# A change to a kernel

A Trainium2 kernel in raw Bass. Each change is traced through the code before it is run; then its result is given, and at the end why.

## The inputs

From the reference program:

~~~python
D_MODEL = 2048
BATCH = 1
SEQ = 256
DEPTH = 2
MEM_LEN = 256
HEAD_DIM = 128
N_MIX_HEADS = 12
N_MEM_HEADS = 4
MIX_WIDTH = N_MIX_HEADS * HEAD_DIM
MEM_WIDTH = N_MEM_HEADS * HEAD_DIM
CAT_WIDTH = MIX_WIDTH + MEM_WIDTH
Q_LORA = 512
KV_LORA = 512
QK_NOPE = 128
QK_ROPE = 64
V_HEAD = HEAD_DIM
ROPE_THETA = 10000.0
Q_BLOCK = 128
MLA_MIX_IN = Q_LORA + KV_LORA + QK_ROPE
MLA_IN = MLA_MIX_IN + MEM_WIDTH
CONV_WIDTH = 4
CHUNK = 64
GDN_MIX_IN = 4 * MIX_WIDTH + 2 * N_MIX_HEADS
GDN_IN = GDN_MIX_IN + MEM_WIDTH
D_FF = 4 * D_MODEL
ALPHA = (2 * DEPTH) ** 0.25
BETA_INIT = (8 * DEPTH) ** -0.25
N_MLA = (DEPTH + 1) // 2
N_GDN = DEPTH // 2
LN_EPS = 1e-5
RMS_EPS = 1e-6
kernel_name = "hybrid_mla_gdn_deepnorm_memory"
_drawn_inputs = setup_inputs
def setup_inputs(seed: int = 0) -> dict:
    key = jax.random.key(seed)
    ks = jax.random.split(key, 24)
    f32 = jnp.float32
    nrm = lambda k, shape, scale: jax.random.normal(k, shape, f32) * scale
    gain = lambda k, shape: 1.0 + 0.02 * jax.random.normal(k, shape, f32)
    offset = jax.random.randint(ks[2], (BATCH, 1), 0, 1024, dtype=jnp.int32)
    positions = (offset + jnp.arange(SEQ, dtype=jnp.int32)[None, :]).astype(jnp.int32)
    dt = jnp.exp(jax.random.uniform(ks[11], (N_GDN, N_MIX_HEADS), f32, np.log(1e-3), np.log(1e-1)))
    return {
        "x": jax.random.normal(ks[0], (BATCH, SEQ, D_MODEL), f32),
        "mem": jax.random.normal(ks[1], (BATCH, MEM_LEN, D_MODEL), f32),
        "positions": positions,
        "mla_w_in": nrm(ks[3], (N_MLA, D_MODEL, MLA_IN), D_MODEL ** -0.5),
        "mla_q_norm": gain(ks[4], (N_MLA, Q_LORA)),
        "mla_w_uq": nrm(ks[5], (N_MLA, Q_LORA, N_MIX_HEADS * (QK_NOPE + QK_ROPE)), Q_LORA ** -0.5),
        "mla_kv_norm": gain(ks[6], (N_MLA, KV_LORA)),
        "mla_w_ukv": nrm(ks[7], (N_MLA, KV_LORA, N_MIX_HEADS * (QK_NOPE + V_HEAD)), KV_LORA ** -0.5),
        "gdn_w_in": nrm(ks[8], (N_GDN, D_MODEL, GDN_IN), D_MODEL ** -0.5),
        "gdn_conv": nrm(ks[9], (N_GDN, CONV_WIDTH, 3 * MIX_WIDTH), CONV_WIDTH ** -0.5),
        "gdn_a_log": jnp.log(jax.random.uniform(ks[10], (N_GDN, N_MIX_HEADS), f32, 1.0, 16.0)),
        "gdn_dt_bias": dt + jnp.log(-jnp.expm1(-dt)),
        "gdn_o_norm": gain(ks[12], (N_GDN, HEAD_DIM)),
        "mem_w_kv": nrm(ks[13], (DEPTH, D_MODEL, 2 * MEM_WIDTH), D_MODEL ** -0.5),
        "w_out": nrm(ks[14], (DEPTH, CAT_WIDTH, D_MODEL), CAT_WIDTH ** -0.5 * BETA_INIT),
        "ln1_g": gain(ks[15], (DEPTH, D_MODEL)),
        "ln1_b": nrm(ks[16], (DEPTH, D_MODEL), 0.02),
        "mlp_w1": nrm(ks[17], (DEPTH, D_MODEL, D_FF), D_MODEL ** -0.5),
        "mlp_w2": nrm(ks[18], (DEPTH, D_FF, D_MODEL), D_FF ** -0.5 * BETA_INIT),
        "ln2_g": gain(ks[19], (DEPTH, D_MODEL)),
        "ln2_b": nrm(ks[20], (DEPTH, D_MODEL), 0.02),
    }
def setup_inputs(seed=0):
    import zlib
    import numpy as np
    out = dict(_drawn_inputs(seed))
    spreads = {}
    factors = {'mla_q_norm': 8.0,
     'mla_kv_norm': 8.0,
     'gdn_o_norm': 29.021,
     'mem': 3.629,
     'mem_w_kv': 3.543}
    for name, (base, spread) in spreads.items():
        noise = np.random.default_rng([zlib.crc32(name.encode()), seed]).standard_normal(out[name].shape)
        drawn = base * np.exp(spread * noise) if base else spread * noise
        out[name] = __import__('jax').numpy.asarray(drawn.astype(out[name].dtype))
    for name, factor in factors.items():
        out[name] = (out[name] * factor).astype(out[name].dtype)
    return out
~~~

## The kernel

This version passes the check below. Parts that the changes do not touch are left out, as marked.

~~~python
from contextlib import ExitStack
import numpy as np
import concourse.bass as bass
from concourse import mybir
F32 = mybir.dt.float32
F32R = mybir.dt.float32r
BF16 = mybir.dt.bfloat16
I32 = mybir.dt.int32
ACT = mybir.ActivationFunctionType
ALU = mybir.AluOpType
AX = mybir.AxisListType
P = 128
D = 2048
S = 256
TT = S // P
KT = D // P
NH = 12
NM = 4
MIXW = NH * P
LORA = 512
ROPE = 64
HR = ROPE // 2
QKD = P + ROPE
FF = 4 * D
DEPTH = 2
ALPHA = (2 * DEPTH) ** 0.25
LN_EPS = 1e-5
# ... lines 28 to 33 left out
CK = 2
CN = 512
PANEL = KT // CK
GROUPS = FF // D
UP = D // CN
GCH = 2 * UP * PANEL
# ... lines 40 to 49 left out
STAGES = [
# ... lines 51 to 57 left out
TURNS = [("mem0", 8), ("x", 8), ("cq", 2), ("ckv", 2), ("ln1_0", 8), ("mem1", 8), ("ln2_0", 8),
# ... lines 59 to 65 left out
PANEL_AT, PANELS = positions([(n, p) for n, p, _ in STAGES])
CHUNK_AT, CHUNKS = positions([(n, p * c) for n, p, c in STAGES])
TURN_AT, NTURNS = positions(TURNS)
# ... lines 69 to 85 left out
    b.xh, o = at("xh", [P, KT, S], F32R, o)
    b.xl, o = at("xl", [P, KT, S], F32R, o)
    h_region = o
    b.hh, o = at("hh", [P, KT, S], F32R, o)
    b.hl, o = at("hl", [P, KT, S], F32R, o)
# ... lines 91 to 95 left out
    b.vcol, o = at("vcol", [P, 3, P], F32, o)
    b.stats, o = at("stats", [P, TT, 4, 6], F32, o)
    b.mv, o = at("mv", [P, TT, 2], F32, o)
    b.rs, o = at("rs", [P, TT], F32, o)
    b.nmr, o = at("nmr", [P, TT], F32, o)
    b.mhalf, o = at("mhalf", [P, 16], F32, o)
# ... lines 102 to 104 left out
    b.xf, o = at("xf", [P, 2, 2 * S], F32, o)
# ... lines 106 to 132 left out
    b.kt, o = at("kt", quad, F32, o)
# ... lines 134 to 176 left out
    b.gb, o = at("gb", [P, 2, D], F32, o)
    return b
class Semaphores:
    def __init__(self, signal):
# ... lines 181 to 187 left out
        self.panel_free = signal("panel_free")
# ... lines 189 to 193 left out
        self.gb_in = signal("gb_in")
# ... lines 195 to 199 left out
        self.turned = signal("turned")
        self.turn_f = signal("turn_f")
        self.turn_hi = signal("turn_hi")
        self.turn_lo = signal("turn_lo")
        self.z_ready = signal("z_ready")
        self.z_sum = signal("z_sum")
        self.pool_step = signal("pool_step")
        self.dve_step = signal("dve_step")
        self.act_step = signal("act_step")
        self.stats_in = signal("stats_in")
# ... lines 210 to 215 stand in the diff
        self.fin = signal("fin")
        self.c_sum = signal("c_sum")
# ... lines 218 to 298 left out
def build(nc, x, mem, positions_, mla_w_in, mla_q_norm, mla_w_uq, mla_kv_norm, mla_w_ukv, gdn_w_in, gdn_conv,
          gdn_a_log, gdn_dt_bias, gdn_o_norm, mem_w_kv, w_out, ln1_g, ln1_b, mlp_w1, mlp_w2, ln2_g, ln2_b, out):
    with ExitStack() as ctx:
        b = place(nc)
        sem = Semaphores(lambda name: ctx.enter_context(nc.semaphore(name)))
        panel_ps = [ctx.enter_context(nc.psum_tensor(f"panel{i}", [P, 2, 512], F32)) for i in range(2)]
        turn_ps = [ctx.enter_context(nc.psum_tensor(f"turn{i}", [P, 512], F32)) for i in range(2)]
# ... lines 306 to 311 left out
        def norm_cols(which, l):
            return {"g1": 0, "b1": 32, "g2": 64, "b2": 96}[which] + 16 * l
        def vcol(tile, c):
            return b.vcol[:, tile, c:c + 1]
        @block.sync
        def _(sp):
# ... lines 318 to 330 left out
            def heads_of(w, kt, width, h0, nh, lo, hi):
                out_ = []
                for k in range(CK):
                    src = w[(kt + k) * P:(kt + k + 1) * P, :].rearrange("p (h c) -> p h c", c=width)[:, h0:h0 + nh, lo:hi]
# ... lines 335 to 341 left out
            def mlp(l, name):
                c0 = CHUNK_AT[name]
                with sp.Fori(0, GROUPS) as g:
                    for u in range(UP):
                        for ci in range(PANEL):
                            load(c0 + u * PANEL + ci,
                                 [(lambda slot: b.raw[:, slot],
                                   mlp_w1[l, ci * CK * P:(ci + 1) * CK * P, bass.ds(g * D + u * CN, CN)]
                                   .rearrange("(t p) n -> p t n", p=P))], g * GCH)
                    for u in range(UP):
                        for ci in range(PANEL):
                            load(c0 + (UP + u) * PANEL + ci,
                                 [(lambda slot: b.raw[:, slot],
                                   mlp_w2[l, bass.ds(g * D + ci * CK * P, CK * P), u * CN:(u + 1) * CN]
                                   .rearrange("(t p) n -> p t n", p=P))], g * GCH)
# ... lines 357 to 368 left out
            for u in range(UP):
                if u == 2:
                    sp.wait_ge(sem.o_lo, NH + NM)
                    gain_rows(ln1_g[0:1, :], ln1_b[0:1, :])
# ... lines 373 to 379 stand in the diff
            load(CHUNK_AT["ab"], [(lambda slot: b.raw[:, slot].rearrange("p t (k c) -> p (t k) c", c=ROPE),
                                   gdn_w_in[0, :, GDN_AB:GDN_AB + ROPE].rearrange("(t p) n -> p t n", p=P))])
# ... lines 382 to 385 left out
            for u in range(UP):
                if u == 2:
                    sp.wait_ge(sem.o_lo, NH + 2 * NM)
# ... lines 389 to 395 stand in the diff
                    sp.wait_ge(sem.fin, 2 * j + t + 1)
                    c = slice(j * CN, (j + 1) * CN)
                    sp.dma_start(out[0, t * P:(t + 1) * P, c], b.z[:, t, c]).then_inc(sem.out_done, 16)
            sp.wait_ge(sem.out_done, 16 * 8)
        @block.tensor
        def _(pe):
            def panel_t(p, c0, chunks, ah, al, ready, off=0, poff=0, part=None):
                ps = panel_ps[p % 2]
                first, after = part or (0, chunks)
                if p >= 2 and first == 0:
                    pe.wait_ge(sem.panel_free, poff + (p - 1))
                for ci in range(first, after):
                    c = c0 + ci
                    slot = c % NSPLIT
                    pe.wait_ge(sem.lo_ready, off + (c + 1))
                    ready(ci)
                    for j in range(4):
                        o = ps[:, j // 2, (j % 2) * S:(j % 2 + 1) * S]
                        cols = slice(j * P, (j + 1) * P)
                        for k in range(CK):
                            kt = ci * CK + k
                            start = ci == 0 and k == 0 and j % 2 == 0
                            stop = ci == chunks - 1 and k == CK - 1
                            nc.tensor.matmul(o, b.whi[:, slot, k, cols], ah[:, kt, :], start=start, stop=False,
                                             skip_group_check=True)
                            nc.tensor.matmul(o, b.whi[:, slot, k, cols], al[:, kt, :], start=False, stop=False,
                                             skip_group_check=True)
# ... lines 423 to 429 stand in the diff
                    pe.wait_ge(sem.panel_free, poff + (p - 1))
                for ci in range(first, after):
                    c = c0 + ci
                    slot = c % NSPLIT
                    pe.wait_ge(sem.lo_ready, off + (c + 1))
                    ready(ci)
                    hi = b.whi[:, slot].rearrange("p t (k c) -> p (t k) c", c=CN * CK // ck)
                    lo = b.wlo[:, slot].rearrange("p t (k c) -> p (t k) c", c=CN * CK // ck)
                    for t in range(TT):
                        for k in range(ck):
                            kt = ci * ck + k
                            toks = slice(t * P, (t + 1) * P)
                            start = ci == 0 and k == 0
                            stop = ci == chunks - 1 and k == ck - 1
                            nc.tensor.matmul(ps[:, t, 0:n], ah[:, kt, toks], hi[:, k, 0:n], start=start, stop=False)
# ... lines 445 to 454 stand in the diff
                        last = nc.tensor.transpose(turn_ps[g % 2][:, (i * TT + t) * P:(i * TT + t + 1) * P],
                                                   src[:, t, kt * P:(kt + 1) * P], b.ident[:, :])
                last.then_inc(sem.turned, 1)
            def after_turn(name, per=CK):
                return lambda ci: pe.wait_ge(sem.turn_lo, TURN_AT[name] + (ci + 1) * per // 2)
# ... lines 460 to 510 left out
            def scores(n, causal, q, k, rope):
                ps = turn_ps[n % 2]
# ... lines 513 to 560 left out
            pe.wait_ge(sem.panel_free, PANEL_AT["out0"])
            mem_heads = [dict(causal=False, q=b.qm[:, h, :], k=b.km[:, h, :], rope=None,
                              v=lambda kb, h=h: b.vm[:, kb, h * P:(h + 1) * P]) for h in range(NM)]
            attention(0, [dict(causal=True, q=b.qn[:, h, :], k=b.kn[:, h, :], rope=(ROPE * (h % 2), h // 2),
# ... lines 565 to 579 stand in the diff
                    mlp_group(l, name, turned, g)
            def mlp_group(l, name, turned, g, done=0):
                p0, c0 = PANEL_AT[name], CHUNK_AT[name]
                off, poff = g * GCH, g * 2 * UP
                for u in range(UP):
                    panel_t(p0 + u, c0 + u * PANEL, PANEL, b.xh, b.xl, after_turn(turned), off, poff,
                            part=(done if u == 0 else 0, PANEL))
# ... lines 587 to 593 stand in the diff
                for i in (2 * k, 2 * k + 1):
                    turn(TURN_AT["mem1"] + i, b.mrow, 2 * i)
                panel_t(PANEL_AT["memk1"], CHUNK_AT["memk1"], PANEL, b.hh, b.hl, after_turn("mem1"), part=(k, k + 1))
# ... lines 597 to 603 stand in the diff
            def conv_turns(g, i):
                p = PANEL_AT[f"q{g}"] + i
# ... lines 606 to 617 left out
            def beside(g, i0, n=1):
                for i in range(i0, i0 + n):
                    if i < PANEL:
                        panel_r(PANEL_AT[f"z{g}"], CHUNK_AT[f"z{g}"], PANEL, b.xh, b.xl, after_turn("ln2_0"),
                                part=(i, i + 1))
# ... lines 623 to 752 left out
            pe.wait_ge(sem.turn_lo, TURN_AT["ln1_1"])
            pe.wait_ge(sem.panel_free, PANEL_AT["out1"])
# ... lines 755 to 762 stand in the diff
                slot = c % NRAW
                uses = chunk_uses(slot, c)
                act.wait_ge(sem.raw_ready[slot], off * (32 // NRAW) + 32 * uses)
                if c >= NSPLIT:
                    act.wait_ge(sem.chunk_used, off + (c - NSPLIT + 1))
                nc.scalar.activation(b.whi[:, c % NSPLIT], b.raw[:, slot], ACT.Copy).then_inc(sem.hi_ready, 1)
            fed = [0]
            def feed(k):
                for _ in range(k):
                    if fed[0] < CHUNKS:
                        split(fed[0])
                        fed[0] += 1
            def panel_end(name, i=0, off=0):
                chunks = {n: c for n, _, c in STAGES}[name]
                c = CHUNK_AT[name] + (i + 1) * chunks
                act.wait_ge(sem.chunk_used, off + c)
            def banks(name, i=0):
                return panel_ps[(PANEL_AT[name] + i) % 2]
            def split_turn(g, dst, kt):
                act.wait_ge(sem.turn_f, g + 1)
                nc.scalar.activation(dst[:, kt:kt + 2, :].rearrange("p k s -> p (k s)"), b.xf[:, g % 2, :],
                                     ACT.Copy).then_inc(sem.turn_hi, 1)
# ... lines 785 to 864 left out
            def exps(n):
# ... lines 866 to 868 left out
                for t in range(TT):
                    last = nc.scalar.activation(b.prob[:, n % 2, t, :], turn_ps[n % 2][:, t * S:(t + 1) * S], ACT.Exp,
                                                bias=b.mx[:, n % 2, t:t + 1], accum_out=b.sums[:, n % 2, t:t + 1])
# ... lines 872 to 878 left out
            def head_hi(n):
                act.wait_ge(sem.o_done, n + 1)
                nc.scalar.activation(b.hh[:, n if n < KT else n - NM, :], o_ps[:, 0:S], ACT.Copy).then_inc(sem.o_hi, 1)
# ... lines 882 to 888 left out
                        head_hi(i - 3)
# ... lines 890 to 908 stand in the diff
                    splits = PANEL - NSPLIT if last_group and u == 2 * UP - 1 else PANEL
                    for j in range(splits if u >= UP else PANEL - 1):
                        split(c0 + NSPLIT + u * PANEL + j, off)
                    if u >= UP:
                        continue
                    panel_end(name, u, off)
                    m = UP * GROUPS * l + u
                    if u >= 2:
                        act.wait_ge(sem.hid_lo, g * UP + (m - 1))
                    for j in range(2):
                        last = nc.scalar.activation(b.relu[:, u % 2, j * CN:(j + 1) * CN], banks(name, u)[:, j, :],
                                                    ACT.Relu)
                    last.then_inc(sem.panel_free, 1)
                    split(c0 + NSPLIT + u * PANEL + PANEL - 1, off)
                    act.wait_ge(sem.sq_done, g * UP + (m + 1))
                    nc.scalar.activation(b.hh[:, 4 * u:4 * u + 4, :].rearrange("p k s -> p (k s)"),
                                         b.relu[:, u % 2, :], ACT.Copy).then_inc(sem.hid_hi, 1)
            def mlp(l, name, last):
                with act.Fori(0, GROUPS - last) as g:
# ... lines 928 to 934 stand in the diff
            for k in range(8):
# ... lines 936 to 950 stand in the diff
                last = nc.scalar.activation(b.vm[:, t, :], banks("memv1")[:, t, :], ACT.Copy)
            last.then_inc(sem.panel_free, 1)
# ... lines 953 to 956 left out
            last.then_inc(sem.panel_free, 1)
# ... lines 958 to 999 left out
            def bank_out(dst, t, ps, then, scale=1.0):
                nc.scalar.activation(dst[:, t].rearrange("p h c -> p (h c)"), ps[t][:, :], ACT.Copy,
                                     scale=scale).then_inc(then, 1)
            side_ps = [pt_ps, o_ps]
            def gdn(g):
# ... lines 1005 to 1023 left out
                for l in range(LEVELS):
                    for t in range(TT):
# ... lines 1026 to 1029 left out
                        bank_out(b.ys, t, turn_ps, sem.a_y)
                    if l:
                        feed(1)
                for t in range(TT):
                    act.wait_ge(sem.p_w, n0 + t + 1)
                    bank_out(b.wt, t, turn_ps, sem.a_w, scale=-1.0)
# ... lines 1036 to 1042 left out
                                         ACT.Copy).then_inc(sem.a_o, 1)
                feed(1)
# ... lines 1045 to 1051 stand in the diff
                conv(g, 0)
                feed(PANEL - 1 - early)
# ... lines 1054 to 1059 left out
                conv(g, 2)
                gdn(g)
# ... lines 1062 to 1068 stand in the diff
        @block.vector
        def _(dve):
            steps = [0]
            def link(ins):
                steps[0] += 1
                ins.then_inc(sem.dve_step, 1)
                dve.wait_ge(sem.dve_step, steps[0])
            def split(c, off=0):
                dve.wait_ge(sem.hi_ready, off + (c + 1))
                nc.vector.tensor_tensor(b.wlo[:, c % NSPLIT], b.raw[:, c % NRAW], b.whi[:, c % NSPLIT].bitcast(F32),
                                        ALU.subtract).then_inc(sem.lo_ready, 1)
            fed = [0]
            def feed(k):
                for _ in range(k):
                    if fed[0] < CHUNKS:
                        split(fed[0])
                        fed[0] += 1
            def turn_out(g, kt, gain=None, bias=None):
                dve.wait_ge(sem.turned, g + 1)
                if g >= 2:
                    dve.wait_ge(sem.turn_lo, g - 1)
                if gain is None:
                    nc.vector.tensor_copy(b.xf[:, g % 2, :], turn_ps[g % 2][:, :]).then_inc(sem.turn_f, 1)
                    return
                for i in range(2):
                    c = slice(i * S, (i + 1) * S)
                    if bias is None:
                        last = nc.vector.tensor_scalar(b.xf[:, g % 2, c], turn_ps[g % 2][:, c], gain(kt + i), None,
                                                       ALU.mult)
                    else:
                        last = nc.vector.tensor_scalar(b.xf[:, g % 2, c], turn_ps[g % 2][:, c], gain(kt + i),
                                                       bias(kt + i), ALU.mult, ALU.add)
                last.then_inc(sem.turn_f, 1)
# ... lines 1102 to 1174 left out
            def head_lo(n):
                dve.wait_ge(sem.o_hi, n + 1)
                kt = n if n < KT else n - NM
                nc.vector.tensor_tensor(b.hl[:, kt, :], o_ps[:, 0:S], b.hh[:, kt, :].bitcast(F32),
                                        ALU.subtract).then_inc(sem.o_lo, 1)
            def attention(n0, n):
                for i in range(n0, n0 + n + 3):
                    if i < n0 + n:
                        maxima(i)
                    if n0 <= i - 1 < n0 + n:
# ... lines 1185 to 1254 stand in the diff
            a_rows, b_rows = b.arow[:, :, 0:NH], b.arow[:, :, NH:2 * NH]
            g0, g1 = b.gt[:, 0], b.gt[:, 1]
            link(nc.vector.tensor_tensor(a_rows, a_rows, b.dtb[:, :].unsqueeze(1).to_broadcast((P, TT, NH)), ALU.add))
            link(nc.vector.tensor_scalar(g0, a_rows, -1.0, None, ALU.mult))
            link(nc.vector.tensor_tensor(g0, g0, a_rows, ALU.min))
            nc.vector.tensor_scalar(g1, b_rows, -1.0, None, ALU.mult).then_inc(sem.g_raw, 1)
# ... lines 1261 to 1266 left out
            nc.vector.tensor_scalar(b.glog[:, :, :], g0, -1.0, None, ALU.mult).then_inc(sem.gates_set, 1)
# ... lines 1268 to 1274 left out
            def conv(g, i):
# ... lines 1276 to 1278 left out
                for j in range(TAPS - 1):
                    shift = TAPS - 1 - j
                    for h in range(GH):
                        blk = i * NH + g * GH + h
                        ps = panel_ps[p % 2][:, h // 2, h % 2 * S:(h % 2 + 1) * S]
# ... lines 1284 to 1317 left out
            def gdn(g):
# ... lines 1319 to 1368 left out
                for j in range(NC):
# ... lines 1370 to 1389 left out
                    if j == 0:
                        nc.vector.tensor_copy(nxt, turn_ps[1][:, :]).then_inc(sem.d_s, 1)
                    else:
                        dve.wait_ge(sem.pool_s, g * (NC - 2) + j)
                        nc.vector.tensor_tensor(nxt, turn_ps[1][:, :], b.st[:, 2].rearrange("p h c -> p (h c)"),
                                                ALU.add).then_inc(sem.d_s, 1)
# ... lines 1396 to 1399 left out
                nc.vector.tensor_reduce(b.ss[:, 2, :], heads(b.nt), AX.X, ALU.add).then_inc(sem.o_ss, 1)
                feed(1)
                dve.wait_ge(sem.o_rs, g + 1)
                link(times(b.orow[:, :, :, :], b.orow[:, :, :, :], factor(2)))
                times(flat(b.orow), flat(b.orow), flat(b.zr)).then_inc(sem.or_set, 1)
# ... lines 1405 to 1411 stand in the diff
                feed(early)
                conv(g, 0)
# ... lines 1414 to 1418 left out
                unit_rows(g)
                feed(2)
# ... lines 1421 to 1441 stand in the diff
        @block.gpsimd
        def _(pool):
            steps = [0]
            def link(ins):
                steps[0] += 1
                ins.then_inc(sem.pool_step, 1)
                pool.wait_ge(sem.pool_step, steps[0])
            for m in (b.ident, b.identb):
# ... lines 1450 to 1452 left out
                if m is b.ident:
                    nc.gpsimd.engine_nop().then_inc(sem.const_set, 1)
# ... lines 1455 to 1461 left out
            def turn_lo(g, hi, lo, kt):
                pool.wait_ge(sem.turn_hi, g + 1)
                nc.gpsimd.tensor_tensor(lo[:, kt:kt + 2, :].rearrange("p k s -> p (k s)"), b.xf[:, g % 2, :],
                                        hi[:, kt:kt + 2, :].rearrange("p k s -> p (k s)").bitcast(F32),
                                        ALU.subtract).then_inc(sem.turn_lo, 1)
            def rsqrt(out_, in_, scale, eps, n):
                link(nc.gpsimd.tensor_scalar(out_, in_, scale, eps, ALU.mult, ALU.add))
                return nc.gpsimd.tensor_tensor(out_, out_, b.mhalf[:, 0:n], ALU.pow)
# ... lines 1470 to 1481 left out
            for l in range(LEVELS):
                same(b.blk[:, :], 2 << l)
                m = b.level[:, l, :]
                link(nc.gpsimd.tensor_tensor(m, b.blk[:, :], b.tri[:, :], ALU.subtract))
                link(nc.gpsimd.affine_select(out=m, in_=m, compare_op=ALU.is_ge, fill=0.0, base=0, pattern=[[1, P]],
                                             channel_multiplier=-1))
                link(nc.gpsimd.tensor_copy(b.tri[:, :], b.blk[:, :]))
# ... lines 1489 to 1496 stand in the diff
            def rotate(x1, x2, t, n, o1, o2):
                sin, cos = (b.trig[:, i, t, :].unsqueeze(1).to_broadcast((P, n, HR)) for i in range(2))
                tmp = [b.rtmp[:, i, 0:n * HR].rearrange("p (n c) -> p n c", c=HR) for i in range(4)]
                nc.gpsimd.tensor_tensor(tmp[0], x1, cos, ALU.mult)
# ... lines 1501 to 1510 left out
            pool.wait_ge(sem.panel_free, PANEL_AT["kr"] + 1)
# ... lines 1512 to 1515 left out
            for k in range(2):
                turn_lo(TURN_AT["ckv"] + k, b.ch, b.cl, 4 + 2 * k)
            pool.wait_ge(sem.panel_free, PANEL_AT["qnope"])
            for t in range(TT):
                ins = rotate(b.qrrow[:, t, :, 0:HR], b.qrrow[:, t, :, HR:ROPE], t, NH, b.qrrow[:, t, :, 0:HR],
# ... lines 1521 to 1541 stand in the diff
                        pool.wait_ge(sem.hid_hi, g * UP + (UP * GROUPS * l + u + 1))
                        nc.gpsimd.tensor_tensor(b.hl[:, 4 * u:4 * u + 4, :].rearrange("p k s -> p (k s)"),
# ... lines 1544 to 1557 stand in the diff
                    if g:
                        pool.wait_ge(sem.or_set, g)
                    nc.gpsimd.tensor_tensor(b.tg[:, t], b.tri[:, :].unsqueeze(1).to_broadcast((P, GH, P)),
                                            b.glog[:, t, g * GH:(g + 1) * GH].unsqueeze(2).to_broadcast((P, GH, P)),
                                            ALU.mult).then_inc(sem.tg_set, 1)
# ... lines 1563 to 1565 left out
                nc.gpsimd.tensor_scalar(b.ss[:, 0, :], b.ss[:, 0, :], float(P) ** -0.5, None, ALU.mult).then_inc(sem.g_rs, 1)
                for l in range(LEVELS):
                    for t in range(TT):
# ... lines 1569 to 1575 left out
                        nc.gpsimd.tensor_tensor(b.bm[:, t], b.nt[:, t],
                                                b.level[:, l, :].unsqueeze(1).to_broadcast((P, GH, P)),
                                                ALU.mult).then_inc(sem.bm_set, 1)
                for j in range(1, NC - 1):
                    pool.wait_ge(sem.d_s, g * (NC - 1) + j)
                    nc.gpsimd.tensor_tensor(b.st[:, 2], b.st[:, j % 2],
                                            b.el[:, j, g * GH:(g + 1) * GH].unsqueeze(2).to_broadcast((P, GH, P)),
                                            ALU.mult).then_inc(sem.pool_s, 1)
                pool.wait_ge(sem.o_ss, g + 1)
                rsqrt(b.ss[:, 2, :], b.ss[:, 2, :], 1.0 / P, RMS_EPS, TT * GH).then_inc(sem.o_rs, 1)
                for k in range(2):
                    turn_lo(TURN_AT[f"gdn{g}"] + k, b.hh, b.hl, g * GH + 2 * k)
            pool.wait_ge(sem.gates_set, 1)
# ... lines 1589 to 1598 stand in the diff
def kernel(**inputs):
# ... lines 1600 to 1613 left out
~~~

## The check

Each version is built for the chip and then run in the instruction-level simulator with its race detector on. The run must end, and the outputs must be finite and agree with the reference within bounds. A version can fail by a data race, a semaphore race, a deadlock, NaN or inf, wrong values, a read of memory that it has not written, or a refusal by the build. The simulator fills memory that was never written with NaN and refuses most reads of bytes that still belong to an earlier tile. The race detector takes semaphore waits and drains, with what follows from them, as order. Queue order serves between TensorE's matmuls and transposes, except in the row-tile case below; on another engine it does not order a compute instruction's write after an earlier compute instruction's read, whatever the distance. It also counts as data races, when nothing orders them, two engines on one PSUM bank and 32-partition quadrant, reads included; two matmuls from different row tiles of one tiling mode into one bank and quadrant; and two Pool instructions in which different Q7 cores both read or both write the same 16 partitions, the cores being counted from each operand's start partition. A wait on an engine's compute instruction covers its earlier compute instructions. Most reads of SBUF or PSUM bytes last written under another tensor's name are refused, padding included.

## Change 1, to the kernel above

~~~diff
--- before.py
+++ after.py
@@ -210,6 +210,9 @@
         self.ln_mv = signal("ln_mv")
         self.ln_rs = signal("ln_rs")
         self.ln_n = signal("ln_n")
+        self.ln_first = signal("ln_first")
+        self.ln_nmr = signal("ln_nmr")
+        self.half_rows = signal("half_rows")
         self.sq_done = signal("sq_done")
         self.hid_hi = signal("hid_hi")
         self.hid_lo = signal("hid_lo")
@@ -373,7 +376,7 @@
                     sp.dma_start(b.mrow[:, :, :], mem[0].rearrange("(t p) n -> p t n", p=P)).then_inc(sem.mem_in, 16)
                 panel(CHUNK_AT["out0"] + u * PANEL, w_out[0], u * CN)
             mlp(0, "mlp0")
-            sp.wait_ge(sem.z_ready, 2)
+            sp.wait_ge(sem.z_ready, 1)
             gain_rows(ln2_g[0:1, :], ln2_b[0:1, :])
             panel(CHUNK_AT["memk1"], mem_w_kv[1], 0)
             panel(CHUNK_AT["memv1"], mem_w_kv[1], CN)
@@ -389,7 +392,7 @@
                     gain_rows(ln1_g[1:2, :], ln1_b[1:2, :])
                 panel(CHUNK_AT["out1"] + u * PANEL, w_out[1], u * CN)
             mlp(1, "mlp1")
-            sp.wait_ge(sem.z_ready, 4)
+            sp.wait_ge(sem.z_ready, 3)
             gain_rows(ln2_g[1:2, :], ln2_b[1:2, :])
             for j in range(4):
                 for t in range(TT):
@@ -423,7 +426,7 @@
                             last = nc.tensor.matmul(o, b.wlo[:, slot, k, cols], ah[:, kt, :], start=False,
                                                     stop=stop, skip_group_check=True)
                     last.then_inc(sem.chunk_used, 1)
-            def panel_r(p, c0, chunks, ah, al, ready, n=CN, ck=CK, off=0, poff=0, part=None):
+            def panel_r(p, c0, chunks, ah, al, ready, n=CN, ck=CK, off=0, poff=0, part=None, ends_rows=False):
                 ps = panel_ps[p % 2]
                 first, after = part or (0, chunks)
                 if p >= 2 and first == 0:
@@ -445,10 +448,14 @@
                             nc.tensor.matmul(ps[:, t, 0:n], ah[:, kt, toks], lo[:, k, 0:n], start=False, stop=False)
                             last = nc.tensor.matmul(ps[:, t, 0:n], al[:, kt, toks], hi[:, k, 0:n], start=False,
                                                     stop=stop)
+                        if ends_rows and ci == chunks - 1 and t == 0:
+                            last.then_inc(sem.half_rows, 1)
                     last.then_inc(sem.chunk_used, 1)
-            def turn(g, src, kts):
+            def turn(g, src, kts, both=False):
                 if g >= 2:
                     pe.wait_ge(sem.turn_f, g - 1)
+                    if both:
+                        pe.wait_ge(sem.turn_hi, g - 1)
                 for i in range(2):
                     for t in range(TT):
                         kt = kts + i
@@ -565,15 +572,19 @@
                                v=lambda kb, h=h: b.vrows[:, kb, h * P:(h + 1) * P]) for h in range(NH)] + mem_heads)
             pe.wait_ge(sem.o_lo, NH + NM)
             for u in range(UP):
-                panel_r(PANEL_AT["out0"] + u, CHUNK_AT["out0"] + u * PANEL, PANEL, b.hh, b.hl, lambda ci: None)
-            def norm_turns(name, k0, first, after):
+                panel_r(PANEL_AT["out0"] + u, CHUNK_AT["out0"] + u * PANEL, PANEL, b.hh, b.hl, lambda ci: None,
+                        ends_rows=u == UP - 1)
+            def norm_turns(name, n, first, after):
                 for k in range(first, after):
-                    pe.wait_ge(sem.ln_n, k0 + 2 * (k // 2) + 2)
-                    turn(TURN_AT[name] + k, b.z, 2 * k)
-            def mlp(l, name, turned, k0):
+                    if k < 2:
+                        pe.wait_ge(sem.ln_first, 2 * n + k + 1)
+                    else:
+                        pe.wait_ge(sem.ln_n, 2 * 3 * n + 2 * (k // 2))
+                    turn(TURN_AT[name] + k, b.z, 2 * k, both=True)
+            def mlp(l, name, turned, n):
                 p0, c0 = PANEL_AT[name], CHUNK_AT[name]
                 for k in range(PANEL // 2):
-                    norm_turns(turned, k0, 2 * k, 2 * k + 2)
+                    norm_turns(turned, n, 2 * k, 2 * k + 2)
                     panel_t(p0, c0, PANEL, b.xh, b.xl, after_turn(turned), part=(k, k + 1))
                 mlp_group(l, name, turned, 0, PANEL // 2)
                 with pe.Fori(1, GROUPS) as g:
@@ -587,7 +598,7 @@
                 for u in range(UP):
                     panel_r(p0 + UP + u, c0 + (UP + u) * PANEL, PANEL, b.hh, b.hl,
                             lambda ci: pe.wait_ge(sem.hid_lo, g * UP + (GROUPS * UP * l + ci * CK // UP + 1)),
-                            off=off, poff=poff)
+                            off=off, poff=poff, ends_rows=u == UP - 1)
             mlp(0, "mlp0", "ln1_0", 0)
             pe.wait_ge(sem.mem_in, 32)
             for k in range(PANEL // 2):
@@ -597,7 +608,7 @@
             panel_t(PANEL_AT["memk1"], CHUNK_AT["memk1"], PANEL, b.hh, b.hl, after_turn("mem1"), part=(PANEL // 2, PANEL))
             for k in range(PANEL // 2):
                 panel_r(PANEL_AT["memv1"], CHUNK_AT["memv1"], PANEL, b.hh, b.hl, after_turn("mem1"), part=(k, k + 1))
-                norm_turns("ln2_0", 8, 2 * k, 2 * k + 2)
+                norm_turns("ln2_0", 1, 2 * k, 2 * k + 2)
             panel_r(PANEL_AT["memv1"], CHUNK_AT["memv1"], PANEL, b.hh, b.hl, after_turn("mem1"), part=(PANEL // 2, PANEL))
             panel_r(PANEL_AT["ab"], CHUNK_AT["ab"], 1, b.xh, b.xl, after_turn("ln2_0", KT), n=ROPE, ck=KT)
             side_ps = [pt_ps, o_ps]
@@ -755,8 +766,9 @@
             attention(NH + NM, mem_heads)
             pe.wait_ge(sem.o_lo, NH + 2 * NM)
             for u in range(UP):
-                panel_r(PANEL_AT["out1"] + u, CHUNK_AT["out1"] + u * PANEL, PANEL, b.hh, b.hl, lambda ci: None)
-            mlp(1, "mlp1", "ln1_1", 16)
+                panel_r(PANEL_AT["out1"] + u, CHUNK_AT["out1"] + u * PANEL, PANEL, b.hh, b.hl, lambda ci: None,
+                        ends_rows=u == UP - 1)
+            mlp(1, "mlp1", "ln1_1", 2)
         @block.scalar
         def _(act):
             def split(c, off=0):
@@ -890,19 +902,27 @@
             attention(0, NH + NM)
             feed(UP * PANEL)
             def norm_block(k, j):
-                act.wait_ge(sem.ln_rs, k + 1)
+                act.wait_ge(sem.ln_nmr, k + 1)
                 for t in range(TT):
                     c = slice(j * CN, (j + 1) * CN)
                     nc.scalar.activation(b.z[:, t, c], b.z[:, t, c], ACT.Identity, bias=b.nmr[:, t:t + 1],
                                          scale=b.rs[:, t:t + 1]).then_inc(sem.ln_n, 1)
-            def norm(k, name):
-                norm_block(k, 0)
+            def turned_hi(name, l, which, i):
+                g = TURN_AT[name] + i
+                act.wait_ge(sem.turned, g + 1)
+                for k in range(2):
+                    kt = 2 * i + k
+                    last = nc.scalar.activation(b.xh[:, kt, :], turn_ps[g % 2][:, k * S:(k + 1) * S], ACT.Identity,
+                                                bias=vcol(0, norm_cols("b" + which, l) + kt),
+                                                scale=vcol(0, norm_cols("g" + which, l) + kt))
+                last.then_inc(sem.turn_hi, 1)
+            def norm(k, name, l, which):
                 for j in range(1, 4):
                     norm_block(k, j)
                     for i in (2 * j - 2, 2 * j - 1):
-                        split_turn(TURN_AT[name] + i, b.xh, 2 * i)
+                        turned_hi(name, l, which, i)
                 for i in (6, 7):
-                    split_turn(TURN_AT[name] + i, b.xh, 2 * i)
+                    turned_hi(name, l, which, i)
             def mlp_group(l, name, g, last_group=False):
                 c0, off = CHUNK_AT[name], g * GCH
                 for u in range(2 * UP):
@@ -928,7 +948,7 @@
                     mlp_group(l, name, g)
                 if last:
                     mlp_group(l, name, GROUPS - 1, True)
-            norm(0, "ln1_0")
+            norm(0, "ln1_0", 0, "1")
             mlp(0, "mlp0", LAST == 0)
             fed[0] = CHUNK_AT["memk1"] + NSPLIT
             act.wait_ge(sem.chunk_used, CHUNK_AT["memk1"])
@@ -936,15 +956,15 @@
                 split_turn(TURN_AT["mem1"] + k, b.hh, 2 * k)
                 if k in (3, 5, 7):
                     feed(1)
-            for j in range(4):
+            for j in range(1, 4):
                 norm_block(1, j)
                 feed(1)
-            feed(1)
+            feed(2)
             take_t("memk1", 0, b.km, 0, 1.0)
             for k in range(8):
                 if k % 2 == 0:
                     feed(1)
-                split_turn(TURN_AT["ln2_0"] + k, b.xh, 2 * k)
+                turned_hi("ln2_0", 0, "2", k)
             feed(PANEL // 2)
             panel_end("memv1")
             for t in range(TT):
@@ -1045,7 +1065,7 @@
                 for k in range(2):
                     split_turn(TURN_AT[f"gdn{g}"] + k, b.hh, g * GH + 2 * k)
             feed(PANEL)
-            act.wait_ge(sem.z_ready, 3)
+            act.wait_ge(sem.z_ready, 2)
             for g in range(HG):
                 early = 3 if g else 0
                 feed(early)
@@ -1062,7 +1082,7 @@
             take_t("qm1", 0, b.qm, 0, scale_mem)
             attention(NH + NM, NM)
             feed(UP * PANEL)
-            norm(2, "ln1_1")
+            norm(2, "ln1_1", 1, "1")
             mlp(1, "mlp1", True)
             for j in range(4):
                 norm_block(3, j)
@@ -1185,70 +1205,137 @@
                         divide(i - 1)
                     if i - 3 >= n0:
                         head_lo(i - 3)
-            def add_rows(name, u, g=0):
+            def add(name, u, t, c, first):
+                ps = panel_ps[(PANEL_AT[name] + u) % 2][:, t, :]
+                if first:
+                    return nc.vector.scalar_tensor_tensor(out=b.z[:, t, c], in0=b.z[:, t, c], scalar=ALPHA, in1=ps,
+                                                          op0=ALU.mult, op1=ALU.add)
+                return nc.vector.tensor_tensor(b.z[:, t, c], ps, b.z[:, t, c], ALU.add)
+            def panel_cols(u):
+                return slice(u % UP * CN, (u % UP + 1) * CN)
+            def all_used(name, u, g):
                 chunks = {n: c for n, _, c in STAGES}[name]
                 dve.wait_ge(sem.chunk_used, g * GCH + (CHUNK_AT[name] + (u + 1) * chunks))
-                c = slice(u % UP * CN, (u % UP + 1) * CN)
-                for t in range(TT):
-                    last = nc.vector.tensor_tensor(b.z[:, t, c], panel_ps[(PANEL_AT[name] + u) % 2][:, t, :], b.z[:, t, c],
-                                                   ALU.add)
+            def add_rows(name, u, g=0, first=True, stats=True):
+                all_used(name, u, g)
+                for t in range(TT):
+                    last = add(name, u, t, panel_cols(u), first)
                 last.then_inc(sem.panel_free, 1)
+                if not stats:
+                    return
                 dve.wait_ge(sem.panel_free, g * 2 * UP + (PANEL_AT[name] + u + 1))
                 for t in range(TT):
-                    nc.vector.bn_stats(b.stats[:, t, u % UP, :], b.z[:, t, c]).then_inc(sem.stats_in, 1)
-            def stage_sums(panels):
-                dve.wait_ge(sem.stats_in, TT * panels)
-                for t in range(TT):
-                    last = nc.vector.bn_aggr(b.mv[:, t, :], b.stats[:, t, :, :].rearrange("p a c -> p (a c)"))
-                last.then_inc(sem.ln_mv, 1)
+                    nc.vector.bn_stats(b.stats[:, t, u % UP, :], b.z[:, t, panel_cols(u)])
+            def last_rows(name, u, halves, g=0, first=True):
+                for t in range(TT):
+                    if t == 0:
+                        dve.wait_ge(sem.half_rows, halves)
+                    else:
+                        all_used(name, u, g)
+                    link(add(name, u, t, panel_cols(u), first))
+                    if t == TT - 1:
+                        nc.vector.engine_nop().then_inc(sem.panel_free, 1)
+                    link(nc.vector.bn_stats(b.stats[:, t, u % UP, :], b.z[:, t, panel_cols(u)]))
+                    link(nc.vector.bn_aggr(b.mv[:, t, :], b.stats[:, t, :, :].rearrange("p a c -> p (a c)")))
+                nc.vector.tensor_scalar(b.rs[:, :], b.mv[:, :, 1], LN_EPS, None, ALU.add).then_inc(sem.ln_mv, 1)
+            def norm_factors(n):
+                nc.vector.scalar_tensor_tensor(out=b.nmr[:, :], in0=b.mv[:, :, 0], scalar=-1.0, in1=b.rs[:, :],
+                                               op0=ALU.mult, op1=ALU.mult).then_inc(sem.ln_nmr, 1)
+            def norm_first(n):
+                dve.wait_ge(sem.ln_rs, n + 1)
+                for i in range(2):
+                    for t in range(TT):
+                        c = slice(i * S, (i + 1) * S)
+                        last = nc.vector.tensor_scalar(b.z[:, t, c], b.z[:, t, c], b.mv[:, t, 0:1], b.rs[:, t:t + 1],
+                                                       ALU.subtract, ALU.mult)
+                    last.then_inc(sem.ln_first, 1)
+                    if i == 0:
+                        norm_factors(n)
+            def residual(n, i):
+                if i == 0:
+                    dve.wait_ge(sem.gb_in, 32 * (n + 1))
+                    dve.wait_ge(sem.ln_n, 6 * (n + 1))
+                if i == 4:
+                    dve.wait_ge(sem.dve_step, steps[0])
+                c = slice(i % 2 * (D // 2), (i % 2 + 1) * (D // 2))
+                zc = b.z[:, i // 2 % 2, c]
+                ins = nc.vector.tensor_tensor(zc, zc, b.gb[:, i // 4, c], ALU.mult if i < 4 else ALU.add)
+                if i == 3:
+                    steps[0] += 1
+                    ins.then_inc(sem.dve_step, 1)
+                if i == 7:
+                    ins.then_inc(sem.z_ready, 1)
             attention(0, NH + NM)
-            dve.wait_ge(sem.z_ready, 1)
-            for u in range(UP):
+            for u in range(UP - 1):
                 feed(PANEL - 1)
                 add_rows("out0", u)
-                if u == UP - 1:
-                    stage_sums(UP)
                 feed(1)
+            feed(PANEL - 1)
+            last_rows("out0", UP - 1, 1)
+            feed(1)
+            norm_first(0)
             def norm_out(name, l, which, splits=False):
                 for i in range(8):
                     if splits and i % 2 == 0:
                         feed(1)
-                    turn_out(TURN_AT[name] + i, 2 * i, gain=lambda kt: vcol(0, norm_cols("g" + which, l) + kt),
-                             bias=lambda kt: vcol(0, norm_cols("b" + which, l) + kt))
-            def mlp_group(l, name, g, last_group=False):
+                    g = TURN_AT[name] + i
+                    dve.wait_ge(sem.turned, g + 1)
+                    for k in range(2):
+                        kt = 2 * i + k
+                        c = slice(k * S, (k + 1) * S)
+                        last = nc.vector.tensor_scalar(b.xf[:, g % 2, c], turn_ps[g % 2][:, c],
+                                                       vcol(0, norm_cols("g" + which, l) + kt),
+                                                       vcol(0, norm_cols("b" + which, l) + kt), ALU.mult, ALU.add)
+                    last.then_inc(sem.turn_f, 1)
+                    dve.wait_ge(sem.turn_f, g + 1)
+                    dve.wait_ge(sem.turn_hi, g + 1)
+                    nc.vector.tensor_tensor(b.xl[:, 2 * i:2 * i + 2, :].rearrange("p k s -> p (k s)"), b.xf[:, g % 2, :],
+                                            b.xh[:, 2 * i:2 * i + 2, :].rearrange("p k s -> p (k s)").bitcast(F32),
+                                            ALU.subtract).then_inc(sem.turn_lo, 1)
+            def mlp_group(l, name, g, first=False, stats=False, last_group=False):
                 c0, off = CHUNK_AT[name], g * GCH
                 for u in range(2 * UP):
                     splits = PANEL - NSPLIT if last_group and u == 2 * UP - 1 else PANEL
                     for j in range(min(splits, PANEL - 1)):
                         split(c0 + NSPLIT + u * PANEL + j, off)
+                        if first and u < 2 and j % 2:
+                            residual(2 * l, 4 * u + j // 2)
                     m = UP * GROUPS * l + u
                     if u < UP:
                         dve.wait_ge(sem.panel_free, g * 2 * UP + (PANEL_AT[name] + u + 1))
                         nc.vector.tensor_tensor(b.relu[:, u % 2, :], b.relu[:, u % 2, :], b.relu[:, u % 2, :],
                                                 ALU.mult).then_inc(sem.sq_done, 1)
                     else:
-                        if u == UP:
-                            dve.wait_ge(sem.z_ready, 2 * l + 2)
-                        add_rows(name, u, g)
+                        if u == UP and first:
+                            dve.wait_ge(sem.z_ready, 2 * l + 1)
+                        if stats and u == 2 * UP - 1:
+                            last_rows(name, u, (1 + GROUPS) * (l + 1), g, False)
+                        else:
+                            add_rows(name, u, g, first, stats)
                     if splits == PANEL:
                         split(c0 + NSPLIT + u * PANEL + PANEL - 1, off)
+                        if first and u < 2:
+                            residual(2 * l, 4 * u + 3)
             def mlp(l, name, last):
-                with dve.Fori(0, GROUPS - last) as g:
+                mlp_group(l, name, 0, first=True)
+                with dve.Fori(1, GROUPS - 1) as g:
                     mlp_group(l, name, g)
-                if last:
-                    mlp_group(l, name, GROUPS - 1, True)
+                mlp_group(l, name, GROUPS - 1, stats=True, last_group=last)
             norm_out("ln1_0", 0, "1")
             mlp(0, "mlp0", LAST == 0)
             fed[0] = CHUNK_AT["memk1"] + NSPLIT
             for k in range(8):
                 turn_out(TURN_AT["mem1"] + k, 2 * k)
                 if k == 1:
-                    stage_sums(UP + UP * GROUPS)
+                    norm_first(1)
                 if k in (3, 5, 7):
                     feed(1)
             feed(5)
             norm_out("ln2_0", 0, "2", True)
-            feed(PANEL // 2)
+            for i in range(PANEL // 2):
+                feed(1)
+                residual(1, 2 * i)
+                residual(1, 2 * i + 1)
             feed(1)
             dve.wait_ge(sem.panel_free, PANEL_AT["ab"] + 1)
             dve.wait_ge(sem.gate_in, 32)
@@ -1405,7 +1492,7 @@
                 for k in range(2):
                     turn_out(TURN_AT[f"gdn{g}"] + k, 0, gain=lambda kt: vcol(1, 8))
             feed(PANEL)
-            dve.wait_ge(sem.z_ready, 3)
+            dve.wait_ge(sem.z_ready, 2)
             dve.wait_ge(sem.eg_set, 1)
             for g in range(HG):
                 early = 3 if g else 0
@@ -1421,21 +1508,24 @@
                 conv(g, 2)
                 gdn(g)
             attention(NH + NM, NM)
-            for u in range(UP):
+            for u in range(UP - 1):
                 feed(PANEL - 1)
                 add_rows("out1", u)
-                if u == UP - 1:
-                    stage_sums(2 * UP + UP * GROUPS)
                 feed(1)
+            feed(PANEL - 1)
+            last_rows("out1", UP - 1, 2 + GROUPS)
+            feed(1)
+            norm_first(2)
             norm_out("ln1_1", 1, "1")
             mlp(1, "mlp1", True)
-            stage_sums(2 * (UP + UP * GROUPS))
+            dve.wait_ge(sem.ln_rs, 4)
+            norm_factors(3)
             def finish(k):
                 dve.wait_ge(sem.gb_in, 32 * k)
                 for j in range(4):
                     for t in range(TT):
                         c = slice(j * CN, (j + 1) * CN)
-                        dve.wait_ge(sem.ln_n, 8 * (k - 1) + 2 * j + t + 1)
+                        dve.wait_ge(sem.ln_n, 6 * (k - 1) + 2 * j + t + 1)
                         link(nc.vector.tensor_tensor(b.z[:, t, c], b.z[:, t, c], b.gb[:, 0, c], ALU.mult))
                         nc.vector.tensor_tensor(b.z[:, t, c], b.z[:, t, c], b.gb[:, 1, c], ALU.add).then_inc(sem.fin, 1)
             finish(4)
@@ -1489,8 +1579,6 @@
             link(nc.gpsimd.affine_select(out=b.tri[:, :], in_=b.tri[:, :], compare_op=ALU.is_ge, fill=0.0, base=0,
                                          pattern=[[1, P]], channel_multiplier=-1))
             nc.gpsimd.tensor_scalar(b.negtri[:, :], b.tri[:, :], -NEG, NEG, ALU.mult, ALU.add).then_inc(sem.masks_set, 1)
-            nc.gpsimd.tensor_scalar(b.z[:, :, :].rearrange("p t n -> p (t n)"), b.z[:, :, :].rearrange("p t n -> p (t n)"),
-                                    ALPHA, None, ALU.mult).then_inc(sem.z_ready, 1)
             def row_rs(i):
                 pool.wait_ge(sem.c_sum, i + 1)
                 rsqrt(b.crs[:, i, :], b.css[:, i, :], 1.0 / LORA, RMS_EPS, TT).then_inc(sem.c_rs, 1)
@@ -1521,21 +1609,9 @@
                              b.qrrow[:, t, :, HR:ROPE])
                 ins.then_inc(sem.rot_done, 1)
                 pool.wait_ge(sem.rot_done, 2 + t)
-            def norm_factors(k):
-                pool.wait_ge(sem.ln_mv, k + 1)
-                link(rsqrt(b.rs[:, :], b.mv[:, :, 1], 1.0, LN_EPS, TT))
-                link(nc.gpsimd.tensor_tensor(b.nmr[:, :], b.mv[:, :, 0], b.rs[:, :], ALU.mult))
-                nc.gpsimd.tensor_scalar(b.nmr[:, :], b.nmr[:, :], -1.0, None, ALU.mult).then_inc(sem.ln_rs, 1)
-            def norm(k, name):
-                for i in range(8):
-                    turn_lo(TURN_AT[name] + i, b.xh, b.xl, 2 * i)
-                gb = b.gb[:, :, :].rearrange("p a n -> p (a n)")
-                pool.wait_ge(sem.gb_in, 32 * (k + 1))
-                link(nc.gpsimd.tensor_scalar(gb, gb, ALPHA, None, ALU.mult))
-                for t in range(TT):
-                    link(nc.gpsimd.tensor_tensor(b.z[:, t, :], b.z[:, t, :], b.gb[:, 0, :], ALU.mult))
-                    last = nc.gpsimd.tensor_tensor(b.z[:, t, :], b.z[:, t, :], b.gb[:, 1, :], ALU.add)
-                last.then_inc(sem.z_ready, 1)
+            def norm_rsqrt(n):
+                pool.wait_ge(sem.ln_mv, n + 1)
+                nc.gpsimd.tensor_tensor(b.rs[:, :], b.rs[:, :], b.mhalf[:, 0:TT], ALU.pow).then_inc(sem.ln_rs, 1)
             def mlp(l):
                 with pool.Fori(0, GROUPS) as g:
                     for u in range(UP):
@@ -1544,14 +1620,11 @@
                                                 b.relu[:, u % 2, :],
                                                 b.hh[:, 4 * u:4 * u + 4, :].rearrange("p k s -> p (k s)").bitcast(F32),
                                                 ALU.subtract).then_inc(sem.hid_lo, 1)
-            norm_factors(0)
-            norm(0, "ln1_0")
+            norm_rsqrt(0)
             mlp(0)
+            norm_rsqrt(1)
             for k in range(8):
                 turn_lo(TURN_AT["mem1"] + k, b.hh, b.hl, 2 * k)
-                if k == 1:
-                    norm_factors(1)
-            norm(1, "ln2_0")
             def gdn(g):
                 n0 = g * TT
                 for t in range(TT):
@@ -1589,10 +1662,9 @@
             pool.wait_ge(sem.eg_set, 1)
             for g in range(HG):
                 gdn(g)
-            norm_factors(2)
-            norm(2, "ln1_1")
+            norm_rsqrt(2)
             mlp(1)
-            norm_factors(3)
+            norm_rsqrt(3)
 _INS = ["x", "mem", "positions", "mla_w_in", "mla_q_norm", "mla_w_uq", "mla_kv_norm", "mla_w_ukv", "gdn_w_in",
         "gdn_conv", "gdn_a_log", "gdn_dt_bias", "gdn_o_norm", "mem_w_kv", "w_out", "ln1_g", "ln1_b", "mlp_w1",
         "mlp_w2", "ln2_g", "ln2_b"]
~~~

### Trace

1. Hunks in order.
- New semaphores `ln_first`, `ln_nmr`, `half_rows`.
- Sync: thresholds on `z_ready` 2→1 and 4→3, ahead of loads into `b.gb`.
- PE `panel_r`: `half_rows` increment after the t=0 matmuls of the last chunk. `turn`: extra wait on `turn_hi` for `both`. `norm_turns`: waits on `ln_first` and `ln_n`. `ends_rows` for out0, out1 and the last down panel of each MLP group.
- ACT: `norm_block` waits on `ln_nmr`. `turned_hi` reads `turn_ps[g % 2]` and writes `b.xh`. Block 0 is dropped for norms 0 to 2, and one feed is moved.
- DVE: `add`, `add_rows`, `last_rows`, `norm_factors`, `norm_first`, `residual`, and a new `norm_out` that also writes `b.xl`. The first and last MLP groups are peeled from the loop.
- Pool: ALPHA scaling of `z`, the norms, gain and bias, and `xl` are removed. `norm_rsqrt` remains.

2. Does `z_ready` still count right? The old increments were the ALPHA pass plus norms 0, 1 and 2. The new ones come from `residual(n, 7)` for n=0, 1, 2, giving 1, 2, 3. Sync waits 1 and 3. ACT and DVE wait 2 before the GDN part. MLP groups wait `2 * l + 1`, giving 1 and 3. The counts agree.

3. Is ALPHA applied once? out0 and out1 use `first=True`, computing `z*ALPHA + ps` for every u, and `last_rows` defaults to True. In an MLP, group 0 passes `first=True`. Groups 1, 2 and 3 add plainly, and `last_rows(..., g, False)` does too. `gb` is no longer scaled. This equals the old arithmetic. The first load of `z` and its wait stand in omitted lines, so nothing is concluded from them.

4. `half_rows`: out0 gives 1, four groups of mlp0 bring 5, out1 gives 6, and mlp1 brings 10. DVE waits 1, `(1 + GROUPS) * 1 = 5`, `2 + GROUPS = 6` and 10. At t=0 DVE reads `ps[:, 0, :]` while PE may write `ps[:, 1, :]`. The tensor `[P, 2, 512]` F32 has 2048 bytes per t, so these are different banks. For t=1, `all_used` waits for the whole panel. `panel_free` rises only after `link(add)` of t=1. That closes.

5. Statistics: `bn_stats` of u=0..2 carries no increment. The later `link(add(...))` waits on a younger DVE instruction, which covers them before `bn_aggr`. In `last_rows` each of add, stats and aggr is linked. `rs` = variance + eps goes to Pool through `ln_mv`. Pool raises it to the power in place and increments `ln_rs`. `norm_first` waits `ln_rs >= n+1`. Its two scalars, `b.mv[:, t, 0:1]` and `b.rs[:, t:t + 1]`, are both fp32, as the Trainium skill's VectorE page requires. `norm_factors` gives -mean*rs, and ACT waits `ln_nmr`, incremented by norms 0, 1, 2 and once more by `norm_factors(3)`. Rewriting `rs` and `nmr` for the next norm follows `dve.wait_ge(sem.ln_n, 6 * (n + 1))` in `residual`. That closes.

6. Turns of `z`: k=0 reads columns 0..255 and waits `ln_first >= 2n+1`; `norm_first` i=0 writes exactly those. k=1 waits 2n+2. k=2,3 wait `ln_n >= 6n+2`, block 1. k=6,7 wait 6n+6, block 3. For the final norm, `finish(4)` begins at 18+1. The counts agree.

7. `residual` in mlp group 0: with PANEL = 8, j runs 0..6 and the odd j give i = 4u, 4u+1, 4u+2. After the last split comes 4u+3. u=0 multiplies (i=0..3) and u=1 adds (i=4..7). At i=4 the wait on `dve_step` covers the multiplies. PE's transposes of `z` ended before, because `norm_out` waited on `turned` for all eight. In `ln2_0`, four iterations call 2i and 2i+1, again 0..7. That closes.

8. Feeds: ACT after mem1 formerly fed 4+1 and now feeds 3+2, against `feed(5)` on DVE. Pool's `norm_rsqrt(1)` waits on `ln_mv` 2, which `last_rows` of mlp0 raises before any mem1 turn. No cycle appears there.

9. The new readers of the turn bank. PE: `last.then_inc(sem.turned, 1)` after four transposes into `turn_ps[g % 2]`, a `[P, 512]` F32 tensor, one 2 KiB bank on all four quadrants. Formerly only DVE read it in a norm (`turn_out`), and ACT read `b.xf` after `turn_f` in `split_turn`.
Now ACT runs `act.wait_ge(sem.turned, g + 1)` and then `nc.scalar.activation(b.xh[:, kt, :], turn_ps[g % 2][:, k * S:(k + 1) * S], ...)`. DVE in `norm_out` runs `dve.wait_ge(sem.turned, g + 1)` and then `nc.vector.tensor_scalar(b.xf[:, g % 2, c], turn_ps[g % 2][:, c], ...)`.
Is anything between them? Take ln1_0, i=0, g = TURN_AT["ln1_0"]. ACT has finished `norm_block(0, 1)`, whose wait was `ln_nmr >= 1`, raised in `norm_first(0)` before this turn is read. DVE's next wait is `turned >= g+1`. Both are released by the same increment. DVE's waits `turn_f >= g+1` and `turn_hi >= g+1` stand after its PSUM reads, ahead of the `xl` subtraction. ACT never waits on `turn_f` in `turned_hi`.

10. Could an earlier turn's semaphores order the pair? For i=1, DVE has waited `turn_hi` for g, which orders ACT's reads of turn g before DVE's reads of turn g+1. ACT's reads of turn g+1 remain unordered with DVE's of the same turn. For i=7 the pattern is the same. Every one of the eight turns in each of ln1_0, ln2_0 and ln1_1 has an ACT read and a DVE read of the same bank and the same quadrants with no order. The Trainium skill's PSUM page states that ScalarE and VectorE reading one bank × quadrant together raises `PSUM_COLLISION`, reads against reads included, and that colliding readers mostly get wrong data. The check counts the same pair as a data race. The question of step 9 therefore ends in a fault.

11. PE's reuse of the bank: `turn(..., both=True)` waits `turn_f >= g-1` and `turn_hi >= g-1`, so both readers of turn g-2 are done. This guards PE against each reader, not the readers against each other.

12. `b.xf` in `norm_out`: writing `xf[g % 2]` follows DVE's own subtraction of g-2. The wait `turn_f >= (g-1)+1` is on a younger DVE instruction and covers it. The `xl` subtraction waits on `turn_hi` before reading `b.xh`. Before ln2_0, PE had waited `turn_lo` through all of mem1 in the last memk1 chunks, so Pool's reads of `xf` are over. That closes.

13. Weighing: arithmetic, counts and feeds hold. The only fault found is the unordered pair of PSUM reads, first met at ln1_0's first turn, before any output. It is structural: both sides wait only on `turned`, so the race detector can see it whatever the timing. The new operands show no form to refuse: one PSUM input per DVE instruction, and Pool touches no PSUM. The forecast is a data race reported as a PSUM bank conflict between ACT's `turned_hi` and DVE's `norm_out`.

Verdict before the run: it fails with a data race (chance of passing: 3 in 100).

### Result

The version failed with a data race.

~~~text
PsumBankConflict: PSUM bank conflict (core 0): Activation READ(turn0) and the earlier DVE READ(turn0) both use PSUM bank 4, partitions 0-31, and nothing orders them: the earlier instruction is DVE instruction #260 and engine Activation is only synchronized with DVE instructions through #256.
Prior Instruction I-17010 : DVE TensorScalarPtr out=[dt.float32@xf_70_set+256:[[1024, 128], [1, 256]]] in=[dt.float32@turn0_set+256:[[512, 128], [1, 256]], dt.float32@vcol_61_set+1:[[384, 128], [1, 1]], dt.float32@vcol_61_set+33:[[384, 128], [1, 1]]] op0=AluOpType.mult reverse0=False op1=AluOpType.add reverse1=False apply_transpose=False is_tensor_scalar_addr=False is_scalar_tensor_tensor=False is_tensor_tensor_scan=False negate_second_output=False  update:S[turn_f]++1
Current Instruction I-14537 : ACT Activation wait:S[turned]>=21 out=[dt.float32r@xh_52_set:[[4096, 128], [1, 256]]] in=[dt.float32@turn0_set:[[512, 128], [1, 256]], dt.float32@vcol_61_set+32:[[384, 128], [1, 1]], dt.float32@vcol_61_set:[[384, 128], [1, 1]], 0] func=ActivationFunctionType.Identity 
~~~

## Trying a fix

Step 9 found this pair: TURN_AT["ln1_0"] is 8+8+2+2 = 20, so `turned_hi` waits `turned` >= 21 and reads turn0 beside DVE #260, the second `norm_out` read. ACT is synchronized only through #256. A repair must order the two readers; `turn_f` already follows both DVE reads.

~~~diff
--- before.py
+++ after.py
@@ -910,5 +910,5 @@
             def turned_hi(name, l, which, i):
                 g = TURN_AT[name] + i
-                act.wait_ge(sem.turned, g + 1)
+                act.wait_ge(sem.turn_f, g + 1)
                 for k in range(2):
                     kt = 2 * i + k
~~~

DVE raises `turn_f` after its second PSUM read, so ACT's reads follow both, in all three norms. DVE's own wait on `turned` carries the transposes' order to ACT. No cycle arises: DVE raises `turn_f` before waiting on `turn_hi`, and PE waits only for turn g-2. The remaining risk is a second fault that this one hid, such as the dropped first wait before `z` is read, whose load stands in left-out lines. Chance of passing: 83 in 100.

The patched version passed the check.

The run confirms that waiting for `turn_f` orders ACT's reads behind DVE's, and that in the simulator no second fault stood behind the first; the patched version was not run on a chip. It cures the fault and keeps ACT's direct PSUM reads. It gives up the overlap of the two engines' reads of one turn, which the bank rule forbids anyway. The one edited wait in `turned_hi` serves all three norms.

## Why change 1 failed

The deciding rule is per bank and quadrant, two reads included, so the disjoint columns of the two reads do not help. It stands in the check's text and in the Trainium skill's PSUM page. Before the change `split_turn` waited for `sem.turn_f` and read `b.xf`, so in a norm's turns DVE alone read the bank. That page measured error 1004 and mostly wrong data on trn2 when such reads overlap, so a chip can be harmed too wherever the two reads coincide.

The trace in hindsight. Step 9 decided it, and step 10 added that the rule covers two reads.

Step 8 is false in "raises before any mem1 turn". `last_rows` precedes DVE's own `turn_out` calls; PE's first mem1 transposes wait for `mem_in` and `turn_f`, not for `ln_mv`. Its finding of no cycle stands. In step 5, what the VectorE page requires of the two scalars is one shared dtype, not fp32 as such; both being fp32 meets it.

The failing run stopped at the first ln1_0 turn and did not reach the other turns that step 10 names. The patched version changes no count of `half_rows`, `ln_first`, `ln_n` or `z_ready`, and its pass supports steps 2, 4 and 6 for the simulator.

To carry over. When a change lets a second engine read a PSUM result directly, check that something orders the two readers against each other within the bank and quadrant; a shared wait on the producer, or a wait placed after the reads, does not.
